# A change to a kernel

A Trainium2 kernel in Tile. Each change is traced through the code before it is run; then its result is given, and at the end why.

## The inputs

From the reference program:

~~~python
D_MODEL = 1024
BATCH = 1
SEQ = 1024
DEPTH = 1
MIX_WIDTH = D_MODEL
N_MLSTM_HEADS = 4
MLSTM_HEAD_DIM = 128
MLSTM_WIDTH = N_MLSTM_HEADS * MLSTM_HEAD_DIM
N_SB_HEADS = 8
SB_HEAD_DIM = 64
SB_WIDTH = N_SB_HEADS * SB_HEAD_DIM
CONV_WIDTH = 4
MLSTM_CHUNK = 128
SB_BLOCK = 128
PROJ_WIDTH = 4 * MLSTM_WIDTH + 2 * N_MLSTM_HEADS + 3 * SB_WIDTH
PROJ_SPLITS = (2 * MLSTM_WIDTH, 3 * MLSTM_WIDTH, 4 * MLSTM_WIDTH,
               4 * MLSTM_WIDTH + N_MLSTM_HEADS, 4 * MLSTM_WIDTH + 2 * N_MLSTM_HEADS)
MEM_TOKENS = 256
N_XATTN_HEADS = 4
XATTN_HEAD_DIM = D_MODEL // N_XATTN_HEADS
PEER_HEADS = 8
PEER_N_KEYS = 128
PEER_N_EXPERTS = PEER_N_KEYS * PEER_N_KEYS
PEER_TOPK = 16
PEER_QUERY_DIM = 256
PEER_HALF = PEER_QUERY_DIM // 2
PEER_CHUNK = 128
EPS = 1e-6
kernel_name = 'hymba_mlstm_stickbreak_peer_block'
_drawn_inputs = setup_inputs
def setup_inputs(seed: int = 0) -> dict:
    key = jax.random.key(seed)
    ks = jax.random.split(key, 24)
    f32 = jnp.float32
    def nrm(k, shape, scale):
        return jax.random.normal(k, shape, f32) * scale
    def gain(k, shape):
        return 1.0 + 0.02 * jax.random.normal(k, shape, f32)
    return {
        'x': nrm(ks[0], (BATCH, SEQ, D_MODEL), 1.0),
        'mem': nrm(ks[1], (BATCH, MEM_TOKENS, D_MODEL), 1.0),
        'mix_norm_g': gain(ks[2], (DEPTH, D_MODEL)),
        'w_in': nrm(ks[3], (DEPTH, D_MODEL, PROJ_WIDTH), D_MODEL ** -0.5),
        'conv_w': nrm(ks[4], (DEPTH, CONV_WIDTH, 2 * MLSTM_WIDTH), CONV_WIDTH ** -0.5),
        'conv_b': nrm(ks[5], (DEPTH, 2 * MLSTM_WIDTH), 0.02),
        'igate_b': nrm(ks[6], (DEPTH, N_MLSTM_HEADS), 0.1),
        'fgate_b': jnp.linspace(3.0, 6.0, N_MLSTM_HEADS, dtype=f32)[None, :] + nrm(ks[7], (DEPTH, N_MLSTM_HEADS), 0.1),
        'mlstm_norm_g': gain(ks[8], (DEPTH, MLSTM_WIDTH)),
        'sb_norm_g': gain(ks[9], (DEPTH, SB_WIDTH)),
        'w_out': nrm(ks[10], (DEPTH, MIX_WIDTH, D_MODEL), MIX_WIDTH ** -0.5),
        'xattn_norm_g': gain(ks[11], (DEPTH, D_MODEL)),
        'mem_norm_g': gain(ks[12], (DEPTH, D_MODEL)),
        'xattn_wq': nrm(ks[13], (DEPTH, D_MODEL, D_MODEL), D_MODEL ** -0.5),
        'xattn_wkv': nrm(ks[14], (DEPTH, D_MODEL, 2 * D_MODEL), D_MODEL ** -0.5),
        'xattn_wo': nrm(ks[15], (DEPTH, D_MODEL, D_MODEL), D_MODEL ** -0.5),
        'ffn_norm_g': gain(ks[16], (DEPTH, D_MODEL)),
        'peer_wq': nrm(ks[17], (DEPTH, D_MODEL, PEER_HEADS * PEER_QUERY_DIM), D_MODEL ** -0.5),
        'peer_subkeys': nrm(ks[18], (DEPTH, PEER_HEADS, 2, PEER_N_KEYS, PEER_HALF), PEER_HALF ** -0.5),
        'peer_u': nrm(ks[19], (DEPTH, PEER_N_EXPERTS, D_MODEL), D_MODEL ** -0.5),
        'peer_v': nrm(ks[20], (DEPTH, PEER_N_EXPERTS, D_MODEL), (PEER_HEADS * PEER_TOPK) ** -0.5),
        'final_norm_g': gain(ks[21], (D_MODEL,)),
    }
def setup_inputs(seed=0):
    import zlib
    import numpy as np
    out = dict(_drawn_inputs(seed))
    spreads = {}
    factors = {'conv_b': 5.302,
     'igate_b': 64.0,
     'mlstm_norm_g': 5.578,
     'sb_norm_g': 5.44,
     'xattn_norm_g': 8.0,
     'mem_norm_g': 8.0,
     'ffn_norm_g': 56.755,
     'final_norm_g': 7.566}
    for name, (base, spread) in spreads.items():
        noise = np.random.default_rng([zlib.crc32(name.encode()), seed]).standard_normal(out[name].shape)
        drawn = base * np.exp(spread * noise) if base else spread * noise
        out[name] = __import__('jax').numpy.asarray(drawn.astype(out[name].dtype))
    for name, factor in factors.items():
        out[name] = (out[name] * factor).astype(out[name].dtype)
    return out
~~~

## The kernel

This version passes the check below. Parts that the changes do not touch are left out, as marked.

~~~python
from contextlib import ExitStack
import numpy as np
import concourse.bass as bass
import concourse.tile as tile
from concourse import mybir
F32 = mybir.dt.float32
F32R = mybir.dt.float32r
BF = mybir.dt.bfloat16
I32 = mybir.dt.int32
U32 = mybir.dt.uint32
AF = mybir.ActivationFunctionType
OP = mybir.AluOpType
AX = mybir.AxisListType
PSUM = bass.MemoryType.PSUM
EPS = 1e-6
NEG = -1.0e30
D = 1024
KC = 8
NH = 8
K16 = 16
CANDS = [16 // (i + 1) for i in range(16)]
NCAND = sum(CANDS)
GAIN = {"mix": 0, "xattn": 8, "mem": 16, "ffn": 24, "head": 32, "convb": 40, "convw": 48}
C_ID, C_TRI, C_MU, C_ST, C_IO, C_SN, C_END = 0, 128, 256, 384, 512, 640, 768
TC = 16
NB = 8
def constants():
    c = np.zeros((128, C_END), np.float32)
    p = np.arange(128)[:, None]
    f = np.arange(128)[None, :]
    c[:, C_ID:C_ID + 128] = p == f
    c[:, C_TRI:C_TRI + 128] = -(p >= f).astype(np.float32)
    c[:, C_MU:C_MU + 128] = np.where(p <= f, 0.0, NEG)
    c[:, C_ST:C_ST + 128] = p < f
    c[:, C_SN:C_SN + 128] = np.where(p < f, 0.0, NEG)
    c[:, C_IO:C_IO + 128] = f
    return c
class Layer:
    stm = lambda self, n, b: ('sq', self.stb)
    def __init__(self, ctx, tc, A, out, S, groups, dbg=None, dense=(), zrate=5, zn=2, sub0=False, fill0=False, kvn=20, fills=(3, 3, 3, 3), banks=(3, 2, 2, 1), off=2000, act_rstd=True, lead=3, wb=5, uvb=6, mxb=1, stb=9, xt=0, pqb=1, nmb=2, yw=1, uvx=0, yo=4, urb=2, vrb=3, gb=3, tg=("ps", "ps"), ra=(1, 1, 1), cap=99, ring=24, flr=(1, 0, 0)):
        self.tg, self.ra, self.cap, self.flr, self.ring = tg, ra, cap, flr, ring
        self.pqb, self.nmb = pqb, nmb
        self.yw = yw
        self.yo, self.uvx, self.ng = yo, uvx, 0
        self.urb, self.vrb, self.gb = urb, vrb, gb
        self.xt, self.scat = xt, []
        self.ctx, self.tc, self.nc, self.A, self.out = ctx, tc, tc.nc, A, out
        self.S, self.groups, self.dbg = S, groups, dbg or {}
        self.dl, self.nd, self.zrate = list(dense), len(dense), zrate
        self.zn, self.sub0, self.fill0 = zn, sub0, fill0
        self.kvn, self.kvf = kvn, 0
        self.banks, self.off = dict(zip(("ps", "pt", "pz", "so"), banks)), off
        self.act_rstd, self.lead = act_rstd, lead
        self.wb, self.uvb, self.mxb, self.stb = wb, uvb, mxb, stb
        self.fills, self.filler = fills, iter(())
        nc = self.nc
        e = ctx.enter_context
        self.cp = e(tc.tile_pool(name="cp", bufs=1))
        self.gp = e(tc.tile_pool(name="gp", bufs=1))
        self.front_ctx = ExitStack()
        f = self.front_ctx.enter_context
        self.fp = f(tc.tile_pool(name="fp", bufs=1))
        self.ps = f(tc.tile_pool(name="ps", bufs=1, space=PSUM))
        self.mix_ctx = ExitStack()
        f = self.mix_ctx.enter_context
        self.mp = f(tc.tile_pool(name="mp", bufs=1, side="right"))
        self.so = f(tc.tile_pool(name="so", bufs=1, space=PSUM, side="right"))
        c = self.cp.tile([128, C_SN], F32, name="consts")
        nc.scalar.dma_start(c, A["consts"][:, :C_SN])
        sn = self.ta([128, 128])
        nc.scalar.dma_start(sn, A["consts"][:, C_SN:C_END])
        self.c = c
        self.ident = c[:, C_ID:C_ID + 128]
        g = self.cp.tile([128, 80], F32, name="gains")
        nc.scalar.dma_start(g, A["gains"])
        self.g = g
        self.b4 = self.cp.tile([4, 2], F32, name="b4")
        nc.scalar.dma_start(self.b4, A["gate_b"])
        self.identb = self.cp.tile([128, 128], BF, name="identb")
        nc.vector.tensor_copy(self.identb, self.ident)
        self.snb = self.cp.tile([128, 128], BF, name="snb")
        nc.vector.tensor_copy(self.snb, sn)
        self.one = self.cp.tile([128, 1], F32, name="one")
        nc.vector.memset(self.one, 1.0)
        self.eps = self.cp.tile([128, 1], F32, name="eps")
        nc.vector.memset(self.eps, EPS)
        self.heps = self.cp.tile([128, 1], F32, name="heps")
        nc.vector.memset(self.heps, -0.5 * EPS)
        self.c15 = self.cp.tile([128, 1], F32, name="c15")
        nc.vector.memset(self.c15, 1.5)
        self.mone = self.cp.tile([128, 1], F32, name="mone")
        nc.vector.memset(self.mone, -1.0)
        self.zero4 = self.cp.tile([4, 1], F32, name="zero4")
        nc.vector.memset(self.zero4, 0.0)
        self.colR = [self.cp.tile([128, 128], F32, name=f"colR{i}") for i in range(2)]
        for r in self.colR:
            nc.vector.memset(r, 0.0)
    def row_bcast(self, dst, name):
        r = self.A[name]
        self.nc.scalar.dma_start(dst, bass.AP(tensor=r.tensor, offset=r.offset, ap=[[0, 128], [1, D]]))
    def is_dense(self, tb):
        return tb in self.dl
    def tables(self):
        p = self.nc.scalar.preload_act_table_set("natural_log_exp_and_others")
        self.tc.keep_in_program_order(p)
    def sigmoid(self, dst, src):
        nc = self.nc
        nc.scalar.activation(dst, src, AF.Exp, scale=-1.0)
        nc.scalar.activation(dst, dst, AF.Ln, bias=self.one)
        nc.scalar.activation(dst, dst, AF.Exp, scale=-1.0)
    def dump(self, name, tile_ap, dst):
        if name in self.dbg:
            self.nc.sync.dma_start(dst(self.dbg[name]), tile_ap)
    def bank(self, tag="ps"):
        return (self.so if tag == "so" else self.ps).tile([128, 512], F32, name=tag, bufs=self.banks[tag])
    def small(self, shape, name, bufs=2, dt=F32):
        return self.fp.tile(shape, dt, name=name, bufs=bufs)
    def msmall(self, shape, name, bufs=2, dt=F32):
        return self.mp.tile(shape, dt, name=name, bufs=bufs)
    def st(self, name, bufs):
        n, b = self.stm(name, bufs)
        return self.mp.tile([128, 512], F32, name=n, bufs=b)
    def ksmall(self, shape, name, bufs=2, dt=F32):
        return self.fp.tile(shape, dt, name=name, bufs=bufs)
    def xs(self):
        return self.fp.tile([128, D], F32, name="xs", bufs=2)
    def b8(self, shape):
        return self.fp.tile(shape, F32, name="b8", bufs=2)
    def ta(self, shape, dt=F32):
        return self.fp.tile(shape, dt, name="ta", bufs=4)
    def fill(self, n):
        tc = self.tc
        tc.cur_priority += self.off
        for _ in range(n):
            next(self.filler, None)
        tc.cur_priority -= self.off
    def rstd(self, ss, n, name, small=None):
        nc = self.nc
        small = small or self.small
        p, k = ss.shape[0], ss.shape[1]
        r = small([p, k], name + "r")
        nc.scalar.activation(r, ss, AF.Ln, scale=1.0 / n, bias=self.eps[:p])
        nc.scalar.activation(r, r, AF.Exp, scale=-0.5)
        y = small([p, k], name + "y")
        if k == 1 and self.act_rstd:
            t = small([p, k], name + "t")
            nc.scalar.activation(y, ss, AF.Identity, scale=-0.5 / n, bias=self.heps)
            nc.scalar.activation(t, r, AF.Square)
            nc.scalar.activation(t, t, AF.Identity, scale=y, bias=self.c15)
            nc.scalar.activation(r, r, AF.Copy, scale=t)
            return r
        nc.vector.tensor_scalar(y, ss, -0.5 / n, -0.5 * EPS, op0=OP.mult, op1=OP.add)
        t = small([p, k], name + "t")
        nc.vector.tensor_mul(t, y, r)
        nc.vector.tensor_mul(t, t, r)
        nc.vector.scalar_tensor_tensor(r, t, 1.5, r, op0=OP.add, op1=OP.mult)
        return r
    def to_T(self, src, dst, col, tt):
        nc = self.nc
        for h in range(2):
            b = self.bank("pt")
            for k in range(4):
                kk = 4 * h + k
                nc.tensor.transpose(b[:, 128 * k:128 * k + 128], src[:, 128 * kk:128 * kk + 128], self.ident)
            for k in range(4):
                c = col + 4 * h + k
                nc.scalar.activation(dst[:, 4 * h + k, 128 * tt:128 * tt + 128], b[:, 128 * k:128 * k + 128], AF.Copy,
                                     scale=self.g[:, c:c + 1])
    def norm_T(self, x, nt, col, dst, keep=None, fill=0, inplace=False):
        nc = self.nc
        for i in range(nt):
# ... lines 172 to 176 left out
            for q in range(2):
                nc.scalar.activation(a[:, 512 * q:512 * q + 512], x(i)[:, 512 * q:512 * q + 512], AF.Copy, scale=r)
            self.to_T(a, dst, col, i)
            if keep is not None:
                keep(i, a)
            yield
        self.fill(fill)
    def wload(self, w, c0):
        W = []
        for i in range(2):
            t = self.wtile([128, 4, 256])
            self.nc.sync.dma_start(t, w[512 * i:512 * i + 512, c0:c0 + 256].rearrange("(k p) n -> p k n", p=128))
            W += [t[:, k, :] for k in range(4)]
        return W
    def wtile(self, shape):
        return self.fp.tile(shape, F32, name="w", bufs=self.wb)
    def proj_feat(self, w, c0, hT, T, evac):
        nc = self.nc
        for j in range(4):
            if j % 2 == 0:
                W = self.wload(w, c0 + 128 * j)
            b = self.bank()
            for k in range(KC):
                nc.tensor.matmul(b[:, :T], W[k][:, 128 * (j % 2):128 * (j % 2) + 128], hT[:, k, :T],
                                 start=k == 0, stop=k == KC - 1)
            evac(j, b[:, :T])
            yield
    def proj_tok(self, w, c0, hT, nt, evac):
        nc = self.nc
        W = [self.wload(w, c0 + 256 * q) for q in range(2)]
        for t in range(nt):
            b = self.bank()
            for q in range(2):
                for k in range(KC):
                    nc.tensor.matmul(b[:, 256 * q:256 * q + 256], hT[:, k, 128 * t:128 * t + 128], W[q][k],
                                     start=k == 0, stop=k == KC - 1)
                if q == 1:
                    evac(t, b)
                yield
    def mem_kv(self):
        nc, A = self.nc, self.A
        m = self.fp.tile([128, 2, D], F32, name="xa", bufs=1)
        nc.sync.dma_start(m, A["mem"].rearrange("(t p) d -> p t d", p=128))
        mT = self.b8([128, KC, 256])
        yield from self.norm_T(lambda i: m[:, i, :], 2, GAIN["mem"], mT)
        self.mk = self.fp.tile([128, KC, 256], F32, name="mk", bufs=1)
        self.mv = self.fp.tile([128, 2, D], F32, name="mv", bufs=1)
        for q in range(2):
            yield from self.proj_feat(A["wkv"], 512 * q, mT, 256,
                                      lambda j, b, q=q: nc.scalar.copy(self.mk[:, 4 * q + j, :], b))
        for q in range(2):
            yield from self.proj_tok(A["wkv"], D + 512 * q, mT, 2,
                                     lambda t, b, q=q: nc.scalar.copy(self.mv[:, t, 512 * q:512 * q + 512], b))
    def setup(self):
        nc, A, S = self.nc, self.A, self.S
        cp = self.cp
        self.tables()
        self.kd = nc.dram_tensor("k_scr", (S // 128, 128, 4, 128), F32, kind="Internal").ap()
        self.vd = nc.dram_tensor("v_scr", (S // 128, 128, 512), F32, kind="Internal").ap()
        self.hist = cp.tile([128, KC, 3], F32, name="hist")
        nc.vector.memset(self.hist, 0.0)
        self.C = cp.tile([128, 4, 129], F32, name="C")
        nc.vector.memset(self.C, 0.0)
        self.m_prev = self.zero4
        NT = S // 128
        self.idx, self.gate = {}, {}
        self.pending = []
        self.state, self.mT = {}, {}
        if self.nd:
            self.xT_d = nc.dram_tensor("xT_scr", (128, KC, 128 * self.nd), F32, kind="Internal").ap()
            self.G_d = nc.dram_tensor("G_scr", (128, 2, 128 * self.nd // TC, 64, TC), F32, kind="Internal").ap()
        self.x2_d = nc.dram_tensor("x2_scr", (S, D), F32, kind="Internal").ap()
        self.xf_d = nc.dram_tensor("xf_scr", (S, D), F32, kind="Internal").ap()
    def part_a(self, t0, nt):
        nc, A = self.nc, self.A
        T = 128 * nt
        xin = []
        def xi(i):
            while len(xin) < min(i + 2, nt):
                xin.append(self.xs())
                j = t0 + len(xin) - 1
                nc.sync.dma_start(xin[-1], A["x"][128 * j:128 * j + 128])
            return xin[i]
        hT = self.mp.tile([128, KC, T], F32, name="hT", bufs=1)
        yield from self.norm_T(xi, nt, GAIN["mix"], hT, inplace=True)
        w_in = A["w_in"]
        def ev_k(j, b):
            kc = self.mp.tile([128, T], F32, name="tk", bufs=1)
            nc.scalar.copy(kc, b)
            nc.scalar.dma_start(self.kd[t0:t0 + nt, :, j, :].rearrange("t p s -> p t s"),
                                kc.rearrange("p (t s) -> p t s", t=nt))
        def ev_v(t, b):
            vc = self.mp.tile([128, 512], F32, name="tk", bufs=1)
            nc.scalar.copy(vc, b)
            nc.scalar.dma_start(self.vd[t0 + t], vc)
        yield from self.proj_feat(w_in, 2568, hT, T, ev_k)
        yield from self.proj_tok(w_in, 3080, hT, nt, ev_v)
        wg = self.msmall([128, KC, 8], "wg", 1)
        nc.sync.dma_start(wg, w_in[:, 2048:2056].rearrange("(k p) n -> p k n", p=128))
        rows = []
        gr = self.msmall([36, T], "gr", 1)
        for i in range(2):
            b = self.bank()
            for k in range(KC):
                nc.tensor.matmul(b[:4, :T], wg[:, k, 4 * i:4 * i + 4], hT[:, k, :T], start=k == 0, stop=k == KC - 1)
            r = gr[32 * i:32 * i + 4, :]
            nc.vector.tensor_scalar(r, b[:4, :T], self.b4[:, i:i + 1], None, op0=OP.add)
            rows.append(r)
        li, lf = rows
        sp = self.ta([4, T])
        nc.scalar.activation(sp, lf, AF.Abs)
        nc.scalar.activation(sp, sp, AF.Exp, scale=-1.0)
        nc.scalar.activation(sp, sp, AF.Ln, bias=self.one[:4])
        nc.vector.scalar_tensor_tensor(lf, lf, 0.0, sp, op0=OP.min, op1=OP.subtract)
        gc = [self.gates(t0 + t, t, li, lf) for t in range(nt)]
        yield
        qs = self.mp.tile([128, 4, T], F32, name="qs", bufs=1)
        yield from self.proj_feat(w_in, 2056, hT, T, lambda j, b: nc.scalar.activation(qs[:, j, :], b, AF.Copy, scale=0.125))
        qk = self.mp.tile([128, KC, T], F32, name="qk", bufs=1)
        def conv(j, b, q):
# ... lines 297 to 312 left out
        v = self.mp.tile([128, nt, 4, 129], F32, name="v", bufs=1)
# ... lines 314 to 316 left out
        o = self.mp.tile([128, nt, 512], F32, name="o", bufs=1)
        def ev_o(t, b):
            self.sigmoid(o[:, t, :], b)
        yield from self.proj_tok(w_in, 1536, hT, nt, ev_o)
        self.state[t0] = (qk, v, o, gc, qs)
    def mixers(self, t0, nt):
        qk, v, o, gc, qs = self.state[t0]
        mT = self.mp.tile([128, KC, 128 * nt], F32, name="mT", bufs=1)
        self.mT[t0] = mT
        for t in range(nt):
            mixed = self.mp.tile([128, D], F32, name="mixed", bufs=self.mxb)
# ... lines 328 to 338 left out
    def post(self, t0, nt):
        nc, A = self.nc, self.A
        T = 128 * nt
        x = self.fp.tile([128, nt, D], F32, name="xa", bufs=1)
# ... lines 343 to 351 left out
    def residual(self, w, aT, nt, x):
        for q in range(2):
            yield from self.proj_tok(w, 512 * q, aT, nt, lambda t, b, q=q: self.nc.vector.tensor_add(
                x[:, t, 512 * q:512 * q + 512], x[:, t, 512 * q:512 * q + 512], b))
    def gates(self, tb, t, li, lf):
        nc = self.nc
        ts = slice(128 * t, 128 * t + 128)
        scale = 128 ** -0.5
        ones4 = self.one[:4].to_broadcast([4, 128])
        R = self.colR[tb % 2]
# ... lines 362 to 365 left out
        M = self.msmall([4, 128], "mM", 1)
# ... lines 367 to 371 left out
        nc.scalar.activation(inter, nM, AF.Exp, bias=self.m_prev)
        nc.scalar.activation(ws, a, AF.Exp, bias=nM[:, 127:128])
        m = self.msmall([4, 128], "mm_")
        nc.vector.tensor_add(m, b, M)
        nc.scalar.activation(em, m, AF.Exp, scale=-1.0)
# ... lines 377 to 387 left out
        nc.vector.tensor_scalar(cw, cw, scale, None, op0=OP.mult)
        return nM, t, col
    def mlstm(self, tb, t, qk, v, o, nM, nt, col, mixed):
        nc = self.nc
        ts = slice(128 * t, 128 * t + 128)
        scale = 128 ** -0.5
# ... lines 394 to 398 left out
        W = self.ta([128, 4, 128])
# ... lines 400 to 451 left out
    def stick(self, t0, t, qs, mixed):
        nc = self.nc
        tb = t0 + t
        ts = slice(128 * t, 128 * t + 128)
        out = self.bank("so")
        S = [None, None]
# ... lines 458 to 518 left out
    def xattn(self, nt, x):
        nc, A = self.nc, self.A
        T = 128 * nt
# ... lines 522 to 564 left out
    def route(self, t0, nt, x):
        nc, A = self.nc, self.A
        T = 128 * nt
# ... lines 568 to 570 left out
        def keep(i, a):
            if self.is_dense(t0 + i):
                return
            r = 128 * (t0 + i)
            nc.vector.tensor_mul(a, a, gr)
            nc.scalar.dma_start(self.xf_d[r:r + 128], a)
# ... lines 577 to 581 left out
        V = nc.vector
        top = [self.ksmall([128, 16, K16], f"ktop{t}", 1) for t in range(nt)]
        ti = [self.ksmall([128, 16, K16], f"kti{t}", 1, U32) for t in range(nt)]
        for q in range(4):
# ... lines 586 to 603 left out
            def ev_q(j, b):
                if j % 2 == 0:
                    qT[j] = self.fp.tile([128, 2, T], F32, name="pq", bufs=self.pqb)
                nc.scalar.copy(qT[j - j % 2][:, j % 2, :], b)
                if j == 2:
                    scores(0, qT[0])
# ... lines 610 to 612 left out
    def flush(self, n=8):
        pend, self.pending = self.pending[:n], self.pending[n:]
        for p in pend:
            yield from self.topk(*p)
    def topk(self, tb, top, ti):
        nc = self.nc
        V = nc.vector
# ... lines 620 to 625 left out
        for dst, src in ((cand, top), (cidx, tf)):
            sv = src.rearrange("p (h c) k -> p h c k", c=2)
            o = 0
            for i in range(8):
                n = CANDS[i]
                V.tensor_add(dst[:, :, o:o + n], sv[:, :, 0, i:i + 1].to_broadcast([128, NH, n]), sv[:, :, 1, :n])
                o += n
            V.tensor_add(dst[:, :, o:o + 8], sv[:, :, 0, 8:], sv[:, :, 1, 0:1].to_broadcast([128, NH, 8]))
        best = self.ksmall([128, NH, K16], "kbest", 1)
        pos = self.ksmall([128, NH, K16], "kpos", 1, U32)
        for h in range(NH):
            s = cand[:, h, :]
# ... lines 638 to 645 left out
        V.tensor_copy(pf, pos)
        ex = self.ksmall([128, NH, K16], "kex", 1)
        iota = self.c[:, C_IO:C_IO + NCAND].rearrange("p (o n) -> p o n", o=1).to_broadcast([128, 8, NCAND])
        for h in range(NH):
            for k in range(0, K16, 8):
                oh = self.ksmall([128, 8, NCAND], "kA", 1)
                V.tensor_tensor(oh, iota, pf[:, h, k:k + 8].rearrange("p (k o) -> p k o", o=1).to_broadcast([128, 8, NCAND]),
                                op=OP.is_equal)
                V.tensor_mul(oh, oh, cidx[:, h:h + 1, :].to_broadcast([128, 8, NCAND]))
                V.tensor_reduce(ex[:, h, k:k + 8], oh, axis=AX.X, op=OP.add)
            yield
        exf = ex.rearrange("p h k -> p (h k)")
        dense = self.is_dense(tb)
        if dense:
            gate = self.ksmall([128, 128], "kbest", 1)
        else:
            gate = self.gate[tb] = self.gp.tile([128, 128], F32, name="gate", bufs=4)
            self.idx[tb] = self.gp.tile([128, 128], I32, name="idx", bufs=4)
            V.tensor_copy(self.idx[tb], exf)
        g = gate.rearrange("p (h k) -> p h k", h=NH)
        be = self.ksmall([128, NH, K16], "kcand", 1)
        V.tensor_sub(be, best, best[:, :, 0:1].to_broadcast([128, NH, K16]))
        best = be
        nc.scalar.activation(best, be, AF.Exp)
        sm = self.ksmall([128, NH], "ksm", 1)
        V.tensor_reduce(sm, best, axis=AX.X, op=OP.add)
        V.reciprocal(sm, sm)
        V.tensor_mul(g, best, sm.rearrange("p (h o) -> p h o", o=1).to_broadcast([128, NH, K16]))
        yield
        if dense:
            yield from self.spread(self.dl.index(tb), exf, gate)
    def spread(self, j, exf, gate):
        nc, V = self.nc, self.nc.vector
        b = self.bank("pt")
        nc.tensor.transpose(b[:, :128], exf, self.ident)
        nc.tensor.transpose(b[:, 128:256], gate, self.ident)
        xi = self.ksmall([128, 3, 128], "kA", 1, I32)
        sl = self.ksmall([128, 3, 128], "ksl", 1)
        V.tensor_copy(xi[:, 0, :], b[:, :128])
        V.tensor_copy(sl[:, 2, :], b[:, 128:256])
        V.tensor_scalar(xi[:, 1, :], xi[:, 0, :], 127, None, op0=OP.bitwise_and)
        V.tensor_scalar(xi[:, 2, :], xi[:, 0, :], 7, None, op0=OP.logical_shift_right)
        V.tensor_scalar(sl[:, 0, :], xi[:, 1, :], -1.0, None, op0=OP.mult)
        V.tensor_copy(sl[:, 1, :], xi[:, 2, :])
        iota = self.c[:, C_IO:C_IO + 128]
        yield
        for c in range(128 // TC):
            st = [self.ksmall([128, 64, TC], "gs", 2) for _ in range(2)]
            for q in range(TC // 4):
                b = self.bank("pt")
                for m in range(2):
                    ab = self.ksmall([128, 2, 2, 128], "ab", 2)
                    for i in range(2):
                        t = TC * c + 4 * q + 2 * m + i
                        nc.scalar.activation(ab[:, 0, i, :], iota, AF.Abs, bias=sl[:, 0, t:t + 1])
                        V.tensor_scalar(ab[:, 1, i, :], iota, sl[:, 1, t:t + 1], sl[:, 2, t:t + 1], op0=OP.is_equal,
                                        op1=OP.mult)
                    nc.scalar.activation(ab[:, 0], ab[:, 0], AF.Relu, scale=-1.0, bias=self.one)
                    for i in range(2):
                        o = 128 * (2 * m + i)
                        nc.tensor.matmul(b[:, o:o + 128], ab[:, 0, i, :], ab[:, 1, i, :], start=True, stop=True)
                bv = b.rearrange("p (t h i) -> p t h i", t=4, h=2)
                for h in range(2):
                    nc.scalar.copy(st[h][:, :, 4 * q:4 * q + 4].rearrange("p i t -> p t i"), bv[:, :, h, :])
                yield
            for h in range(2):
                nc.scalar.dma_start(self.G_d[:, h, (128 // TC) * j + c], st[h])
    def experts(self, tb):
        nc, A = self.nc, self.A
        gp = self.gp
        V = nc.vector
        r = slice(128 * tb, 128 * tb + 128)
        xf = gp.tile([128, D], F32, name="xf", bufs=1)
        nc.scalar.dma_start(xf, self.xf_d[r])
        act = gp.tile([128, 128], F32, name="act", bufs=2)
        y = gp.tile([128, D], F32, name="y", bufs=1)
        CH = 32
        def gather(tbl, s):
            self.ng += 1
            if tb >= 6 and self.uvx and self.ng % (self.uvb + self.uvx) < self.uvx:
                g = self.dp.tile([128, D], F32, name="uvx", bufs=self.uvx)
            else:
                g = gp.tile([128, D], F32, name="uv", bufs=self.uvb)
            nc.gpsimd.indirect_dma_start(out=g, out_offset=None, in_=A[tbl],
                                         in_offset=bass.IndirectOffsetOnAxis(ap=self.idx[tb][:, s:s + 1], axis=0))
            return g
        for c in range(0, 128 + CH, CH):
            for s in range(c, c + CH):
                if s < 128:
                    u = gather("u", s)
                    V.tensor_tensor_reduce(u, u, xf, op0=OP.mult, op1=OP.add, scale=1.0, scalar=0.0,
                                           accum_out=act[:, s:s + 1])
                if s >= CH:
                    k = s - CH
                    v = gather("v", k)
                    if k == 0:
                        V.tensor_scalar(y, v, act[:, k:k + 1], None, op0=OP.mult)
                    else:
                        V.scalar_tensor_tensor(y, v, act[:, k:k + 1], y, op0=OP.mult, op1=OP.add)
            if c < 128:
                gi = nc.scalar.activation(act[:, c:c + CH], act[:, c:c + CH], AF.Gelu)
                self.tables()
                V.tensor_mul(act[:, c:c + CH], act[:, c:c + CH], self.gate[tb][:, c:c + CH])
        x2, fr, t = (gp.tile([128, D], F32, name="uv", bufs=self.uvb) for _ in range(3))
        nc.scalar.dma_start(x2, self.x2_d[r])
        self.row_bcast(fr, "final_row")
        self.finish(tb, lambda q: y[:, 512 * q:512 * q + 512], gp, x2, fr, t)
    def finish(self, tb, y, pool, x2, fr, t):
        nc, V = self.nc, self.nc.vector
        r = slice(128 * tb, 128 * tb + 128)
        for q in range(2):
            V.tensor_add(x2[:, 512 * q:512 * q + 512], x2[:, 512 * q:512 * q + 512], y(q))
        small = lambda shape, nm: pool.tile(shape, F32, name=nm, bufs=2)
        ss = small([128, 1], "fss")
        nc.scalar.activation(t, x2, AF.Square, accum_out=ss)
        self.tables()
        rs = self.rstd(ss, D, "f", small)
        V.scalar_tensor_tensor(t, x2, rs, fr, op0=OP.mult, op1=OP.mult)
        nc.scalar.dma_start(self.out[r], t)
    def dense_head(self):
        nc, tc, V, A = self.nc, self.tc, self.nc.vector, self.A
        N = 128 * self.nd
        self.dense_ctx = ExitStack()
        f = self.dense_ctx.enter_context
        self.dh = f(tc.tile_pool(name="dh", bufs=1, side="right", reuse_waits="tile"))
        self.hps = f(tc.tile_pool(name="hps", bufs=1, space=PSUM, side="right"))
        tc.cur_priority += self.off
        self.xs_ = self.dh.tile([128, 2, KC, N], F32R, name="xs", bufs=1)
        for k in range(KC):
            t = self.dh.tile([128, N], F32, name="ge", bufs=max(2, self.lead))
            nc.sync.dma_start(t, self.xT_d[:, k, :])
            nc.scalar.copy(self.xs_[:, 0, k, :], t)
            V.tensor_sub(self.xs_[:, 1, k, :], t, self.xs_[:, 0, k, :].bitcast(F32))
        self.ges = [self.hmat(i, AF.Copy) for i in range(self.lead)]
        tc.cur_priority -= self.off
    def split(self, pool, src, name, bufs=2):
        hi = pool.tile([128, D], F32R, name=name + "h", bufs=bufs)
        self.nc.scalar.copy(hi, src)
        lo = pool.tile([128, D], F32R, name=name + "l", bufs=bufs)
        self.nc.vector.tensor_sub(lo, src, hi.bitcast(F32))
        return hi, lo
    def hmat(self, i, func, h=None):
        nc = self.nc
        N = 128 * self.nd
        u = self.dh.tile([128, D], F32, name="ur", bufs=self.urb)
        nc.sync.dma_start(u, self.A["uT"][i])
        uh, ul = self.split(self.dh, u, "u")
        h = self.hps.tile([128, 512], F32, name="h", bufs=1) if h is None else h
        n = 0
        for k in range(KC):
            ks = slice(128 * k, 128 * k + 128)
            for a, x in ((uh, 0), (uh, 1), (ul, 0)):
                nc.tensor.matmul(h[:, :N], a[:, ks], self.xs_[:, x, k, :], start=n == 0, stop=n == 3 * KC - 1)
                n += 1
        ge = (self.dh.tile([128, N], F32, name="ge", bufs=max(2, self.lead)) if i < self.lead else
              self.dp.tile([128, N], F32, name="ge", bufs=self.ring))
        nc.scalar.activation(ge, h[:, :N], func)
        return ge
    def dense(self):
        nc, tc, V, A = self.nc, self.tc, self.nc.vector, self.A
        N = 128 * self.nd
        L = self.lead
        dp = self.dp
        pairs = [(t, q) for t in range(self.nd) for q in range(2)]
        yb = {p: self.yps.tile([128, 512], F32, name=f"y{p[0]}{p[1]}", bufs=1) for p in pairs[:7]}
        y8 = None
        if len(pairs) > 7:
            y8 = dp.tile([128, 512], F32, name="y8", bufs=1)
            V.memset(y8, 0.0)
        def gpart(i):
            ge = self.ges[i]
            if i < L:
                nc.scalar.activation(ge, ge, AF.Gelu)
            if i % NB == 0:
                self.Gt = dp.tile([128, N // TC, NB, TC], F32, name="G", bufs=self.gb)
                nc.sync.dma_start(self.Gt, self.G_d[:, i // 64, :, i % 64:i % 64 + NB, :])
            gv = ge.rearrange("p (c t) -> p c t", t=TC)
            V.tensor_mul(gv, gv, self.Gt[:, :, i % NB, :])
            ah = dp.tile([128, N], F32R, name="ah", bufs=1 + self.yw)
            nc.scalar.copy(ah, ge)
            al = dp.tile([128, N], F32R, name="al", bufs=1 + self.yw)
            V.tensor_sub(al, ge, ah.bitcast(F32))
            return ah, al
        def vpart(i):
            v = dp.tile([128, D], F32, name="vr", bufs=self.vrb)
            nc.sync.dma_start(v, A["v"][128 * i:128 * i + 128])
            return self.split(dp, v, "v", 1 + self.yw)
        def ypart(blocks, ps):
            n = len(blocks)
            for t, q in ps:
                ts, qs = slice(128 * t, 128 * t + 128), slice(512 * q, 512 * q + 512)
                acc = (t, q) in yb
                b = yb[t, q] if acc else self.hps.tile([128, 512], F32, name="h", bufs=1)
                for i, (j, a, v) in enumerate(blocks):
                    for m, (x, w) in enumerate(((0, 0), (0, 1), (1, 0))):
                        nc.tensor.matmul(b, a[x][:, ts], v[w][:, qs], start=m == 0 and (j == 0 if acc else i == 0),
                                         stop=m == 2 and (j == 127 if acc else i == n - 1))
                if not acc:
                    V.tensor_add(y8, y8, b)
        prev = []
        with tc.manual_schedule(engines={mybir.EngineType.PE}):
            for i in range(128):
                while len(self.ges) < min(128, max(L + self.ring - 2, i + self.ring - 2)):
                    n = len(self.ges)
                    self.ges.append(self.hmat(n, AF.Gelu, yb[pairs[6]] if i == 0 and n % 2 else None))
                    if len(self.ges) == 128:
                        rows = self.dh.tile([128, self.nd + 1, D], F32, name="xs", bufs=1)
                        for t in range(self.nd):
                            r = 128 * self.dl[t]
                            nc.scalar.dma_start(rows[:, t, :], self.x2_d[r:r + 128])
                        self.row_bcast(rows[:, self.nd, :], "final_row")
                a = gpart(i)
                v = vpart(i)
                prev.append((i, a, v))
                if 0 < i < 127:
                    ypart(prev[-2:-1], pairs[:self.yo])
                    if len(prev) > self.yw:
                        ypart(prev[:-1], pairs[7:])
                    ypart(prev[-2:-1], pairs[self.yo:7])
                    if len(prev) > self.yw:
                        prev = prev[-1:]
            for t, q in pairs[6:] + pairs[:6]:
                ypart(prev if (t, q) not in yb else prev[-2:], [(t, q)])
        for t in [self.nd - 1] + list(range(self.nd - 1)):
            self.finish(self.dl[t], lambda q: yb[t, q] if (t, q) in yb else y8, dp, rows[:, t, :], rows[:, self.nd, :],
                        dp.tile([128, D], F32, name="vr", bufs=self.vrb))
    def build(self, experts=True):
        self.setup()
        t = 0
        starts = []
        for n in self.groups:
            starts.append((t, n))
            t += n
        mem = self.mem_kv()
        for _ in self.part_a(*starts[0]):
            next(mem, None)
        for _ in mem:
            pass
        G = len(starts)
# ... lines 885 to 888 left out
        for i in range(G):
            self.filler = pa
            n = 0
            fl = self.flush()
            for _ in mix:
                if n < self.cap and (i or self.fill0):
                    self.fill(self.ra[0])
                    n += 1
                next(fl, None)
            drain(fl)
            mix = nxt(i + 1, self.mixers)
            def chain(pa=pa, mix=mix):
                for it in (pa, mix):
                    for _ in it:
                        yield
            if i == G - 1 and self.nd:
                self.dense_head()
            self.filler = chain()
            n = 0
            for _ in self.post(*starts[i]):
                n += self.ra[1] if i else self.ra[2]
                self.fill(int(n))
                n -= int(n)
            if i == 0:
                drain(self.flush(self.flr[0]))
            else:
                if self.flr[2] == 1 or self.flr[2] == 2 and i > 1:
                    self.pending.sort(key=lambda q: not self.is_dense(q[0]))
                elif self.flr[2] == 2:
                    self.pending.sort(key=lambda q: self.is_dense(q[0]))
                drain(self.flush(self.flr[1]))
            drain(pa)
            pa = nxt(i + 2, self.part_a)
        for _ in self.flush():
            pass
        self.front_ctx.close()
        tc = self.tc
        if self.nd:
            with tc.tile_pool(name="dp", bufs=1, reuse_waits="tile") as self.dp:
                with tc.tile_pool(name="yps", bufs=1, space=PSUM) as self.yps:
                    self.dense()
                    for tb in range(self.S // 128):
                        if not self.is_dense(tb):
                            self.experts(tb)
            self.dense_ctx.close()
        else:
            for tb in range(self.S // 128):
                self.experts(tb)
def layouts(inp):
    f = lambda n: np.asarray(inp[n])
# ... lines 939 to 948 left out
        "peer_wq": l("peer_wq"),
        "subT": l("peer_subkeys").reshape(16, 128, 128).transpose(2, 0, 1),
        "uT": l("peer_u").reshape(128, 128, KC, 128).transpose(0, 3, 2, 1).reshape(128, 128, D),
        "u": l("peer_u"), "v": l("peer_v"),
    }
    return {k: np.ascontiguousarray(a) for k, a in d.items()}
GROUPS = (1, 2, 2, 2, 1)
def kernel(**inputs):
    import concourse.bacc as bacc
    from concourse.bass_utils import run_bass_kernel_spmd
    nc = bacc.Bacc("TRN2", target_bir_lowering=False, num_devices=1)
    arrays = {k + "_in": a for k, a in layouts(inputs).items()}
    A = {k[:-3]: nc.dram_tensor(k, a.shape, mybir.dt.from_np(a.dtype), kind="ExternalInput").ap()
         for k, a in arrays.items()}
    S = arrays["x_in"].shape[0]
    out = nc.dram_tensor("out_0_dram", (1, S, D), F32, kind="ExternalOutput").ap()
    with tile.TileContext(nc, schedule_with_timeline_sim=True) as tc, ExitStack() as ctx:
        Layer(ctx, tc, A, out[0], S, GROUPS, dense=(3, 4, 5, 6), uvb=5, stb=4, wb=5, ra=(1, 0.6, 0.0), flr=(1, 3, 0),
              ring=5, lead=2, fill0=True, fills=(2, 5), cap=10, zrate=5, banks=(2, 2, 3, 1), off=500, tg=("pt", "pt"),
              vrb=2, gb=2, yw=2).build()
    r = run_bass_kernel_spmd(nc, [arrays], core_ids=[0])
    return r.results[0]["out_0_dram"]
~~~

## The check

Each version is built for the chip and then run in the instruction-level simulator with its race detector on. The run must end, and the outputs must be finite and agree with the reference within bounds. A version can fail by a data race, a semaphore race, a deadlock, NaN or inf, wrong values, a read of memory that it has not written, or a refusal by the build. The simulator fills memory that was never written with NaN and refuses most reads of bytes that still belong to an earlier tile. Tile gives a tile its slot at its first write; tiles of one tag take their slots in the order in which the code first writes them, while other ready work may be reordered; a deadlock over slots is found when the kernel is built.

## Change 1, to the kernel above

~~~diff
--- before.py
+++ after.py
@@ -22,7 +22,7 @@
 NCAND = sum(CANDS)
 GAIN = {"mix": 0, "xattn": 8, "mem": 16, "ffn": 24, "head": 32, "convb": 40, "convw": 48}
 C_ID, C_TRI, C_MU, C_ST, C_IO, C_SN, C_END = 0, 128, 256, 384, 512, 640, 768
-TC = 16
+TC = 8
 NB = 8
 def constants():
     c = np.zeros((128, C_END), np.float32)
@@ -37,7 +37,8 @@
     return c
 class Layer:
     stm = lambda self, n, b: ('sq', self.stb)
-    def __init__(self, ctx, tc, A, out, S, groups, dbg=None, dense=(), zrate=5, zn=2, sub0=False, fill0=False, kvn=20, fills=(3, 3, 3, 3), banks=(3, 2, 2, 1), off=2000, act_rstd=True, lead=3, wb=5, uvb=6, mxb=1, stb=9, xt=0, pqb=1, nmb=2, yw=1, uvx=0, yo=4, urb=2, vrb=3, gb=3, tg=("ps", "ps"), ra=(1, 1, 1), cap=99, ring=24, flr=(1, 0, 0)):
+    def __init__(self, ctx, tc, A, out, S, groups, dbg=None, dense=(), zrate=5, zn=2, sub0=False, fill0=False, kvn=20, fills=(3, 3, 3, 3), banks=(3, 2, 2, 1), off=2000, act_rstd=True, lead=3, wb=5, uvb=6, mxb=1, stb=9, xt=0, pqb=1, nmb=2, yw=1, uvx=0, yo=4, urb=2, vrb=3, gb=3, tg=("ps", "ps"), ra=(1, 1, 1), cap=99, ring=24, flr=(1, 0, 0), br=(1, 1)):
+        self.br = br
         self.tg, self.ra, self.cap, self.flr, self.ring = tg, ra, cap, flr, ring
         self.pqb, self.nmb = pqb, nmb
         self.yw = yw
@@ -134,6 +135,10 @@
         for _ in range(n):
             next(self.filler, None)
         tc.cur_priority -= self.off
+    def behind(self, n=1):
+        for _ in range(n):
+            while self.bg and next(self.bg[0], self) is self:
+                self.bg.pop(0)
     def rstd(self, ss, n, name, small=None):
         nc = self.nc
         small = small or self.small
@@ -240,11 +245,11 @@
         self.m_prev = self.zero4
         NT = S // 128
         self.idx, self.gate = {}, {}
-        self.pending = []
+        self.pending, self.bg = [], []
         self.state, self.mT = {}, {}
         if self.nd:
             self.xT_d = nc.dram_tensor("xT_scr", (128, KC, 128 * self.nd), F32, kind="Internal").ap()
-            self.G_d = nc.dram_tensor("G_scr", (128, 2, 128 * self.nd // TC, 64, TC), F32, kind="Internal").ap()
+            self.G_d = nc.dram_tensor("G_scr", (128, 128 // NB, 128 * self.nd // TC, NB, TC), F32, kind="Internal").ap()
         self.x2_d = nc.dram_tensor("x2_scr", (S, D), F32, kind="Internal").ap()
         self.xf_d = nc.dram_tensor("xf_scr", (S, D), F32, kind="Internal").ap()
     def part_a(self, t0, nt):
@@ -673,43 +678,41 @@
         V.tensor_mul(g, best, sm.rearrange("p (h o) -> p h o", o=1).to_broadcast([128, NH, K16]))
         yield
         if dense:
-            yield from self.spread(self.dl.index(tb), exf, gate)
-    def spread(self, j, exf, gate):
+            self.bg.append(self.spread(self.dl.index(tb), self.columns(exf, gate)))
+    def columns(self, exf, gate):
         nc, V = self.nc, self.nc.vector
         b = self.bank("pt")
         nc.tensor.transpose(b[:, :128], exf, self.ident)
         nc.tensor.transpose(b[:, 128:256], gate, self.ident)
         xi = self.ksmall([128, 3, 128], "kA", 1, I32)
-        sl = self.ksmall([128, 3, 128], "ksl", 1)
+        sl = self.ksmall([128, 3, 128], "ksl", 2)
         V.tensor_copy(xi[:, 0, :], b[:, :128])
         V.tensor_copy(sl[:, 2, :], b[:, 128:256])
         V.tensor_scalar(xi[:, 1, :], xi[:, 0, :], 127, None, op0=OP.bitwise_and)
         V.tensor_scalar(xi[:, 2, :], xi[:, 0, :], 7, None, op0=OP.logical_shift_right)
-        V.tensor_scalar(sl[:, 0, :], xi[:, 1, :], -1.0, None, op0=OP.mult)
-        V.tensor_copy(sl[:, 1, :], xi[:, 2, :])
+        V.tensor_copy(sl[:, :2, :], xi[:, 1:, :])
+        return sl
+    def spread(self, j, sl):
+        nc, V = self.nc, self.nc.vector
         iota = self.c[:, C_IO:C_IO + 128]
-        yield
         for c in range(128 // TC):
-            st = [self.ksmall([128, 64, TC], "gs", 2) for _ in range(2)]
+            st = self.ksmall([128, 128, TC], "gs", 2)
             for q in range(TC // 4):
+                t = TC * c + 4 * q
+                ha = self.ksmall([128, 4, 128], "ha", 2)
+                nc.gpsimd.tensor_tensor(ha, iota.rearrange("p (o n) -> p o n", o=1).to_broadcast([128, 4, 128]),
+                                        sl[:, 0, t:t + 4].rearrange("p (t o) -> p t o", o=1).to_broadcast([128, 4, 128]),
+                                        op=OP.is_equal)
                 b = self.bank("pt")
-                for m in range(2):
-                    ab = self.ksmall([128, 2, 2, 128], "ab", 2)
-                    for i in range(2):
-                        t = TC * c + 4 * q + 2 * m + i
-                        nc.scalar.activation(ab[:, 0, i, :], iota, AF.Abs, bias=sl[:, 0, t:t + 1])
-                        V.tensor_scalar(ab[:, 1, i, :], iota, sl[:, 1, t:t + 1], sl[:, 2, t:t + 1], op0=OP.is_equal,
-                                        op1=OP.mult)
-                    nc.scalar.activation(ab[:, 0], ab[:, 0], AF.Relu, scale=-1.0, bias=self.one)
-                    for i in range(2):
-                        o = 128 * (2 * m + i)
-                        nc.tensor.matmul(b[:, o:o + 128], ab[:, 0, i, :], ab[:, 1, i, :], start=True, stop=True)
-                bv = b.rearrange("p (t h i) -> p t h i", t=4, h=2)
-                for h in range(2):
-                    nc.scalar.copy(st[h][:, :, 4 * q:4 * q + 4].rearrange("p i t -> p t i"), bv[:, :, h, :])
+                bv = b.rearrange("p (n t) -> p n t", t=4)
+                for i in range(4):
+                    hb = self.ksmall([128, 128], "hb", 4)
+                    V.tensor_scalar(hb, iota, sl[:, 1, t + i:t + i + 1], sl[:, 2, t + i:t + i + 1], op0=OP.is_equal,
+                                    op1=OP.mult)
+                    nc.tensor.matmul(bv[:, :, i], ha[:, i, :], hb, start=True, stop=True)
+                nc.scalar.copy(st[:, :, 4 * q:4 * q + 4], bv)
                 yield
-            for h in range(2):
-                nc.scalar.dma_start(self.G_d[:, h, (128 // TC) * j + c], st[h])
+            nc.scalar.dma_start(self.G_d[:, :, (128 // TC) * j + c], st.rearrange("p (b n) t -> p b n t", n=NB))
     def experts(self, tb):
         nc, A = self.nc, self.A
         gp = self.gp
@@ -818,7 +821,7 @@
                 nc.scalar.activation(ge, ge, AF.Gelu)
             if i % NB == 0:
                 self.Gt = dp.tile([128, N // TC, NB, TC], F32, name="G", bufs=self.gb)
-                nc.sync.dma_start(self.Gt, self.G_d[:, i // 64, :, i % 64:i % 64 + NB, :])
+                nc.sync.dma_start(self.Gt, self.G_d[:, i // NB])
             gv = ge.rearrange("p (c t) -> p c t", t=TC)
             V.tensor_mul(gv, gv, self.Gt[:, :, i % NB, :])
             ah = dp.tile([128, N], F32R, name="ah", bufs=1 + self.yw)
@@ -895,6 +898,7 @@
                     self.fill(self.ra[0])
                     n += 1
                 next(fl, None)
+                self.behind(self.br[0])
             drain(fl)
             mix = nxt(i + 1, self.mixers)
             def chain(pa=pa, mix=mix):
@@ -909,6 +913,7 @@
                 n += self.ra[1] if i else self.ra[2]
                 self.fill(int(n))
                 n -= int(n)
+                self.behind(self.br[1])
             if i == 0:
                 drain(self.flush(self.flr[0]))
             else:
@@ -921,6 +926,7 @@
             pa = nxt(i + 2, self.part_a)
         for _ in self.flush():
             pass
+        self.behind(1000)
         self.front_ctx.close()
         tc = self.tc
         if self.nd:
@@ -952,7 +958,7 @@
         "u": l("peer_u"), "v": l("peer_v"),
     }
     return {k: np.ascontiguousarray(a) for k, a in d.items()}
-GROUPS = (1, 2, 2, 2, 1)
+GROUPS = (1, 2, 2, 1, 2)
 def kernel(**inputs):
     import concourse.bacc as bacc
     from concourse.bass_utils import run_bass_kernel_spmd
@@ -963,8 +969,8 @@
     S = arrays["x_in"].shape[0]
     out = nc.dram_tensor("out_0_dram", (1, S, D), F32, kind="ExternalOutput").ap()
     with tile.TileContext(nc, schedule_with_timeline_sim=True) as tc, ExitStack() as ctx:
-        Layer(ctx, tc, A, out[0], S, GROUPS, dense=(3, 4, 5, 6), uvb=5, stb=4, wb=5, ra=(1, 0.6, 0.0), flr=(1, 3, 0),
-              ring=5, lead=2, fill0=True, fills=(2, 5), cap=10, zrate=5, banks=(2, 2, 3, 1), off=500, tg=("pt", "pt"),
+        Layer(ctx, tc, A, out[0], S, GROUPS, dense=(2, 3, 4, 5), uvb=5, stb=4, wb=5, ra=(1, 0.6, 0.0), flr=(1, 3, 0),
+              ring=5, lead=2, fill0=True, fills=(2, 5), cap=10, banks=(2, 2, 3, 1), off=500, tg=("pt", "pt"),
               vrb=2, gb=2, yw=2).build()
     r = run_bass_kernel_spmd(nc, [arrays], core_ids=[0])
     return r.results[0]["out_0_dram"]
~~~

### Trace

**Step 1. The hunks in order.**
- `TC` goes from 16 to 8, which sets the shapes of `G_d`, `gs`, `G` and the view `gv`.
- `br=(1, 1)`, `self.bg` and `behind` are new. They hold a queue of suspended `spread` generators, advanced one yield per call.
- `G_d` becomes (128, 16, 64, 8, 8).
- `spread` splits into `columns` (tags `pt`, `kA`, `ksl` with two slots) and a deferred `spread` (tags `gs`, `ha`, `hb`, `pt`). `ab` disappears.
- One-hot rows for the low index come from `nc.gpsimd.tensor_tensor`, and matmuls write `bv[:, :, i]` with a step of four words.
- The `G` load reads `self.G_d[:, i // NB]`.
- `behind` is called in the mix and post loops and as `behind(1000)` before `front_ctx.close()`.
- `GROUPS` becomes (1, 2, 2, 1, 2) and `dense` becomes (2, 3, 4, 5). The dropped `zrate=5` equals its default.

**Step 2. Does `behind` emit every step?** A live generator yields None, which is not `self`, so the inner loop stops after one step. A finished one returns `self`, is popped, and the next is advanced. Each `spread` has 16 values of `c` times 2 of `q`, so 32 yields. The DMA of a `c` comes when its second yield is resumed; the last comes with StopIteration. Four blocks make 128 yields, under 1000. `setup` makes `bg` before the loops run. No step is lost.

**Step 3. Can `ksl` deadlock with two slots?** `self.columns(exf, gate)` is an argument, so it runs at the append, while its readers come later. Starts are (0,1), (1,2), (3,2), (5,1), (6,2). `flush(1)` and `flush(3)` drain all new top-k work after each post, assuming route queues one entry per block. So `columns` runs for 2 after post 1, for 3 and 4 after post 2, and for 5 after post 3.

The third `ksl` (block 4) needs spread 2 finished, and the fourth (block 5) needs spread 3 finished. Post yields are partly left out, but the printed helpers bound them. Two-block `residual` yields 8 per use. `proj_feat` gives 4 per call, and route runs four such groups, 16, if their yields pass through. Mix steps and cross-attention add more. Thirty-two steps for spread 2 within mix 2 plus post 2, and 32 for spread 3 within mix 3 plus post 3, look reached. Even a small shortfall leaves one waiting `columns` with one of two `pt` slots, and spread needs neither `kA` nor `kbest`. No cycle appears.

**Step 4. The other slots in `spread`.** `ha` has two slots of 2 KiB and is read by four matmuls in the same step. `hb` has four slots, each read by the matmul that follows its write. `b` is evacuated by `nc.scalar.copy` before the yield. `st` for the next `c` comes after the DMA of the previous one. All waits point to earlier code.

**Step 5. Is the matmul output legal?** `bv[:, :, i]` covers words i, i+4, ..., i+508: 128 columns of one 512-word bank. Each matmul has `start=True`. The Trainium skill's PSUM page says this clears written bits over the bank but not data; a later matmul without start would be at risk. Here each product is whole in one matmul, so the other three columns sets keep their values. After i=3 all 512 words are written before the copy. Cleared.

**Step 6. Operands of the GpSimd instruction.** `iota` is `[128,128]` in SBUF, broadcast to `[128,4,128]`. `sl[:, 0, t:t + 4]` is `[128,4]` broadcast along the last dim. `ha` is SBUF fp32. No PSUM operand appears, which is the restriction on that engine. Each core reads only its own partitions, and `sl` comes from VectorE under Tile's waits. The compare is on integers up to 127, exact in fp32.

**Step 7. Do the values agree with the old form?** Formerly `sl[:, 0]` was minus the low index, and Abs followed by Relu(1 − x) made the one-hot. Now `V.tensor_copy(sl[:, :2, :], xi[:, 1:, :])` places low in row 0 and high in row 1 with a conversion to fp32. The sign is positive, as `is_equal` needs. The product has partition = low and column = high, weighted by `sl[:, 2]`, the gate. That is the same matrix.

**Step 8. The G layout.** `st` is `[128, 128, 8]`; its view is `[128, 16, 8, 8]`. The destination `G_d[:, :, 16*j + c]` is `[128, 16, 8, 8]`. For j=3, c=15 the index is 63, the last of 64. A middle trip, j=1, c=7, gives chunk 23, token 184 = 128 + 56, correct. The read `G_d[:, i // NB]` is `[128, 64, 8, 8]`, equal to `Gt`. For i=127, block 15 and row 7 give high index 127. `gv` is `[128, 64, 8]` against `Gt[:, :, 7, :]`, also `[128, 64, 8]`. Every chunk is written, since all spreads end before `dense`.

**Step 9. Dense order and gates.** Non-dense blocks are 0, 1, 6, 7, four `gate` and four `idx` tiles in four slots. `dense_head` runs at i=4 before its post; blocks 2 to 5 were routed by post 3, so their `xT_d` writes can precede. Group 1 now mixes block 1 (not dense) with block 2 (dense). `keep` tests each block by `is_dense(t0 + i)`. The lines that write `xT_d` in route are left out; whether they test each block cannot be closed here.

**Step 10. Does the one-block group in the middle deadlock?** Part_a of group 3 emits 1 + 4 + 2 steps, gates, then the `qs` pieces. New work beside it shares only the tag `pt` with it and its inputs are ready, so it adds no dependence on `qs`. The remaining lines are left out.

**Step 11. Space.** `ab` gave 4 KiB; `ha` takes 4 KiB and `hb` 2 KiB. `ksl` grows by 1.5 KiB. `gs` stays at 2 × 4 KiB and `G` at 16 KiB each. Growth is 3.5 KiB in `fp`; the total cannot be formed because tags are left out. PSUM keeps 2 + 2 + 3 + 1 = 8 banks.

**Step 12. Weighing.** No certain fault was found. The residual risks are the unseen `xT_d` writes for a mixed group, the 3.5 KiB, and slot timing over `ksl`. The riskiest new access is the strided `bv[:, :, i]` write in one bank, closed by `start=True, stop=True` on each matmul and the copy after all four. The forecast is a pass.

Verdict before the run: it passes the check (chance of passing: 79 in 100).

### Result

The version was refused by the build.

~~~text
AssertionError: tensor_tensor on nc.gpsimd: is_equal with in0 dt.float32, in1 dt.float32 and out dt.float32 has no Pool-engine datapath: with a floating-point out the Pool engine runs only pow, or add, subtract and mult on floating-point inputs (neuron-cc: NCC_IBIR766 "the Pool engine only supports pow/add/subtract/mult for float TensorTensor", or NCC_IXCG966 / NCC_IXCG083 when in0 is a 32- or 64-bit integer); use nc.vector.tensor_tensor
  line 974, in kernel: vrb=2, gb=2, yw=2).build()
  line 916, in build: self.behind(self.br[1])
  line 140, in behind: while self.bg and next(self.bg[0], self) is self:
  line 703, in spread: nc.gpsimd.tensor_tensor(ha, iota.rearrange("p (o n) -> p o n", o=1).to_broadcast([128, 4, 128]),
~~~

## Trying a fix

The message refuses `is_equal` with two fp32 inputs and an fp32 output in a `tensor_tensor` on `nc.gpsimd`: with a floating output a `tensor_tensor` on the Pool engine has only pow, or add, subtract and mult on floating-point inputs. Change 1 brings this in at line 703, where `spread` builds `ha` from `iota` and `sl[:, 0, t:t + 4]`, all fp32. Lines 140, 916 and 974 are the callers: `behind`, the post loop and `kernel`. Step 6 checked memory spaces and exactness, but not whether the engine has the operation. One repair is to move this `tensor_tensor` to an engine that compares fp32 tensors. VectorE does this in `topk`, where `oh` compares a broadcast `iota` with a broadcast `pf`. A subtract on Pool would still need further instructions to become a one-hot. No other Pool compute instruction is printed.

~~~diff
--- before.py
+++ after.py
@@ -701,7 +701,7 @@
                 t = TC * c + 4 * q
                 ha = self.ksmall([128, 4, 128], "ha", 2)
-                nc.gpsimd.tensor_tensor(ha, iota.rearrange("p (o n) -> p o n", o=1).to_broadcast([128, 4, 128]),
-                                        sl[:, 0, t:t + 4].rearrange("p (t o) -> p t o", o=1).to_broadcast([128, 4, 128]),
-                                        op=OP.is_equal)
+                V.tensor_tensor(ha, iota.rearrange("p (o n) -> p o n", o=1).to_broadcast([128, 4, 128]),
+                                sl[:, 0, t:t + 4].rearrange("p (t o) -> p t o", o=1).to_broadcast([128, 4, 128]),
+                                op=OP.is_equal)
                 b = self.bank("pt")
                 bv = b.rearrange("p (n t) -> p n t", t=4)
~~~

The comparison now has the form that `topk` already builds on VectorE; shapes, slots and values stay as they were, and the change keeps its batched one-hot, deferred `spread` and new `G_d` layout. No space is added by the patch. The refusal stopped the build at the first `spread` step, so the stepped matmul output, the two `ksl` slots and the 3.5 KiB growth in `fp` remain untested. Those weigh moderately against a likely pass. Chance of passing: 80 in 100.

The patched version was refused by the build.

~~~text
ValueError: Not enough space for pool "mp" with 63.46875 kb per partition, max_allocated=0 in MemoryType.SB. There was 60.21875 kb per partition left
  Pool allocated at kernel.py:67
  line 971, in kernel: with tile.TileContext(nc, schedule_with_timeline_sim=True) as tc, ExitStack() as ctx:
~~~

### A second try, on top of the first

The first cause was right: the `is_equal` refusal is gone, and a space fault that it hid now shows. Pool `mp`, opened at line 67, needs 63.46875 kb per partition and finds 60.21875, a shortage of 3.25; line 971 is the `with` around the build. Change 1 removed `ab`, two slots of 2 KiB. It added `ha`, two of 2 KiB, `hb`, four of 0.5 KiB, and a second 1.5 KiB slot of `ksl`: 3.5 KiB more in `fp`. A repair must free at least 3.25. A second slot of `gs`, `[128, 128, TC]` fp32, holds 4 KiB and serves overlap only, since each chunk's store is issued before the next chunk's first copy. Cutting `ksl` instead would make a later `columns` wait on an unfinished `spread`.

~~~diff
--- before.py
+++ after.py
@@ -697,5 +697,5 @@
         iota = self.c[:, C_IO:C_IO + 128]
         for c in range(128 // TC):
-            st = self.ksmall([128, 128, TC], "gs", 2)
+            st = self.ksmall([128, 128, TC], "gs", 1)
             for q in range(TC // 4):
                 t = TC * c + 4 * q
~~~

The 4 KiB freed exceed the 3.25 KiB shortage, so `mp` should fit with 0.75 KiB over. `dh`, opened later, sums to 60 KiB from its printed tags and so should fit beside `fp` too, if `mp` has closed by then. With one `gs` slot a chunk's first copy waits for the previous store, which comes earlier in the code, so no cycle arises. Still untested are the stepped matmul output and the order around `ksl`. Chance of passing: 82 in 100.

The patched version passed the check.

The run confirms both cures: the fp32 compare builds on VectorE, and `mp` fits with one `gs` slot; the patched version was not run on a chip. The stepped matmul output and the `ksl` order hold in the simulator. The lines that close `mp` are left out, so the second try could not show from the print that `dh` fits; the passing run shows it. Given up are the move of the compare to Pool and the overlap of a chunk's store with the next chunk's first copy. Both faults are cured, with nothing silenced.

## Why change 1 failed

Two rules decide the case. By the build's message, a `tensor_tensor` on the Pool engine has no comparison with a floating-point output; before the change the only one-hot compare in `spread` was a `V.tensor_scalar`, and the low index used `AF.Abs` and `AF.Relu` on ScalarE. All pools open at once must also fit in a partition; before the change `fp` was 3.5 KiB smaller, which left `mp` 0.25 KiB to spare.

On a chip. The build refuses this version, so no program exists and nothing reaches a chip.

The trace in hindsight. Step 6 went wrong. It tested PSUM access, partition ownership and exactness, and closed with "The compare is on integers up to 127, exact in fp32." It never asked whether Pool has `is_equal` with an F32 output. The printed code shows the operation and the F32 default of `ksmall`; the rule itself comes from the message.

Step 11 counted the growth of 3.5 KiB rightly and said that the total could not be formed from the printed lines. Step 12 carried that growth as a risk, and it was the second fault. The message about `mp` supplied the missing total, so the code as printed did not settle it.

Step 3's finding of no cycle over `ksl` holds: the patched version keeps two slots and passes. Its count of mix steps for spread 2 does not fit the traceback, however. The first advance of any spread came from `self.behind(self.br[1])` in a post loop, so no mix step had advanced it before.

Step 12 left the Pool compare out of its risks and named the strided `bv[:, :, i]` write as the riskiest new access. The patched version keeps it and passes, as Step 5 argued.

To carry over. When a change moves an elementwise instruction to GpSimd, check the ALU op together with the input and output dtypes: by this message a `tensor_tensor` with a float output may use only pow, or add, subtract and mult on float inputs, so a `tensor_tensor` comparison such as `is_equal` with a float output has to run elsewhere, for example on VectorE. When new tiles outgrow those they replace and the pool total is not shown, count the growth as a risk of refusal; one way to offset it is to give up a slot that serves overlap only.
